# A change to a kernel

A Trainium2 kernel in Tile for eight cores. Each change is traced through the code before it is run; then its result is given, and at the end why.

## The inputs

From the reference program:

~~~python
D_MODEL = 1024
BATCH = 1
SEQ = 256
DEPTH = 2
DEC_BATCH = 1
DEC_SEQ = 256
PAST_LEN = 128
GRID_W = 64
HEAD_DIM = 64
A_HEADS = D_MODEL // 256
A_V_DIM = 2 * HEAD_DIM
A_WIDTH = A_HEADS * A_V_DIM
B_HEADS = D_MODEL // 128
B_WIDTH = B_HEADS * HEAD_DIM
AB_IN = 3 * A_WIDTH + 3 * B_WIDTH
C_HEADS = D_MODEL // HEAD_DIM
C_KV_HEADS = C_HEADS // 4
C_GROUP = C_HEADS // C_KV_HEADS
C_IN = (C_HEADS + 2 * C_KV_HEADS) * HEAD_DIM
ROPE_AXIS_DIM = HEAD_DIM // 2
ROPE_THETA = 10000.0
NA_ROWS_MAX = 8
NA_COLS = 16
Q_BLOCK = 128
D_FF = 2816
NORM_EPS = 1e-6
N_EVEN = (DEPTH + 1) // 2
N_ODD = DEPTH // 2
kernel_name = 'hybrid_diff_na_axial_gqa_macaron_encoder'
~~~

The reference program's inputs, by name, type and shape, before any split over the cores:

~~~text
x_prompt: bfloat16 [1, 256, 1024]
x_sample: bfloat16 [1, 256, 1024]
ffn1_norm: bfloat16 [2, 1024]
ffn1_w_gate: bfloat16 [2, 1024, 2816]
ffn1_w_up: bfloat16 [2, 1024, 2816]
ffn1_w_down: bfloat16 [2, 2816, 1024]
mix_norm: bfloat16 [2, 1024]
ab_w_in: bfloat16 [1, 1024, 3072]
ab_w_out: bfloat16 [1, 1024, 1024]
a_q_norm: bfloat16 [1, 64]
a_k_norm: bfloat16 [1, 64]
a_lambda_q1: bfloat16 [1, 64]
a_lambda_k1: bfloat16 [1, 64]
a_lambda_q2: bfloat16 [1, 64]
a_lambda_k2: bfloat16 [1, 64]
a_sub_norm: bfloat16 [1, 128]
b_q_norm: bfloat16 [1, 64]
b_k_norm: bfloat16 [1, 64]
b_rpb: bfloat16 [1, 8, 15, 31]
c_w_in: bfloat16 [1, 1024, 1536]
c_w_out: bfloat16 [1, 1024, 1024]
c_q_norm: bfloat16 [1, 64]
c_k_norm: bfloat16 [1, 64]
ffn2_norm: bfloat16 [2, 1024]
ffn2_w_gate: bfloat16 [2, 1024, 2816]
ffn2_w_up: bfloat16 [2, 1024, 2816]
ffn2_w_down: bfloat16 [2, 2816, 1024]
final_norm: bfloat16 [2, 1024]
~~~

## The kernel

This version passes the check below.

~~~python
import math
from contextlib import ExitStack
import ml_dtypes
import numpy as np
import concourse.bass as bass
from concourse import mybir
BF = mybir.dt.bfloat16
H16 = mybir.dt.float16
F32 = mybir.dt.float32
F32R = mybir.dt.float32r
ALU = mybir.AluOpType
ACTF = mybir.ActivationFunctionType
AX = mybir.AxisListType
ENG = mybir.EngineType
GROUPS = [list(range(8))]
D, T, NK, TOK = 1024, 256, 8, 32
FF = 352
EPS = 1e-6
ALL = ("core_a", "core_b", "hbm")
KT = [(0, 128), (128, 128), (256, 96)]
def input_shard_spec():
    return {
        "ffn1_w_gate": (None, None, ALL),
        "ffn1_w_up": (None, None, ALL),
        "ffn1_w_down": (None, ALL, None),
        "ffn2_w_gate": (None, None, ALL),
        "ffn2_w_up": (None, None, ALL),
        "ffn2_w_down": (None, ALL, None),
        "b_rpb": (None, ALL, None, None),
        "c_w_out": (None, ALL, None),
    }
def _tables():
    ident = np.eye(128, dtype=np.float32)
    ones = np.full((128, 128), 1.0 / D, np.float32)
    blk = np.zeros((128, 128), np.float32)
    blk[:64, :64] = 1.0 / 64
    blk[64:, 64:] = 1.0 / 64
    ones128 = np.full((128, 128), 1.0 / 128, np.float32)
    rot = np.zeros((128, 128), np.float32)
    for m in range(128):
        if m % 32 < 16:
            rot[m + 16, m] = -1.0
        else:
            rot[m - 16, m] = 1.0
    c = np.arange(64)
    start = np.clip(c - 8, 0, 48)
    win = (c[None, :] >= start[:, None]) & (c[None, :] < start[:, None] + 16)
    m01 = np.tile(win.astype(np.float32), (2, 1))
    mneg = np.where(m01 > 0, 0.0, -1e30).astype(np.float32)
    mats = np.concatenate([ones, blk, ones128, rot, m01, mneg], axis=1)
    t = np.arange(T)
    p = np.arange(128)
    d = p % 64
    inv = (10000.0 ** (-np.arange(0, 32, 2, dtype=np.float32) / 32)).astype(np.float32)
    pos = np.where((d // 32 == 0)[:, None], (t // 64)[None, :], (t % 64)[None, :]).astype(np.float32)
    ang = pos * inv[d % 16][:, None]
    cs = np.concatenate([np.cos(ang), np.sin(ang)], axis=1)
    alibi = np.zeros((8, 128, T), np.float32)
    for r in range(8):
        slope = 2.0 ** (-8.0 * (r // 2 + 1) / 4)
        q = (r % 2) * 128 + np.arange(128)
        alibi[r] = -slope * np.abs(q[:, None] - t[None, :])
    bf = ml_dtypes.bfloat16
    ids = np.concatenate([ident.astype(bf).view(np.uint16), ident.astype(np.float16).view(np.uint16)], axis=1).view(bf)
    late = np.concatenate([mats, cs], axis=1).astype(np.float32)
    return ids, late, alibi.astype(bf)
def kernel(tc, ins, outs):
    nc = tc.nc
    ids_np, late_np, alibi_np = _tables()
    ids_d = nc.inline_tensor(ids_np, name="ids")
    late_d = nc.inline_tensor(late_np, name="latec")
    alibi_d = nc.inline_tensor(alibi_np, name="alibi")
    es = ExitStack()
    with es:
        es.enter_context(tc.manual_schedule(engines={ENG.PE, ENG.Activation, ENG.DVE, ENG.SP}))
        wp = es.enter_context(tc.sbuf_pool(name="wp", bufs=1))
        sb = es.enter_context(tc.sbuf_pool(name="sb", bufs=1))
        ps = es.enter_context(tc.psum_pool(name="ps", bufs=1))
        dr = es.enter_context(tc.tile_pool(name="dr", bufs=1, space=bass.MemoryType.DRAM))
        def psum(shape, tag, dt=F32):
            return ps.tile(shape, dt, name=tag, tag=tag, bufs={"gu": 3, "dn": 4, "ms": 1}[tag])
        nc.scalar.preload_act_table_set("natural_log_exp_and_others")
        xnames = ("x_prompt", "x_sample")
        x_tok = [sb.tile([128, 2, D], BF, name=f"xtok{s}", tag=f"part{s}") for s in range(2)]
        x_own = [sb.tile([TOK, D], BF, name=f"xown{s}", tag=f"u{s + 1}") for s in range(2)]
        def load_x(s):
            nc.sync.dma_start(out=x_tok[s][:], in_=ins[xnames[s]][0, :, :].rearrange("(i p) d -> p i d", p=128))
        load_x(0)
        load_x(1)
        ids = wp.tile([128, 256], BF, name="ids_sb")
        nc.scalar.dma_start(out=ids[:], in_=ids_d[:, :])
        ident, id16 = ids[:, 0:128], ids[:, 128:256].bitcast(H16)
        grow1 = wp.tile([16, 128], BF, name="grow1")
        nc.scalar.dma_start(out=grow1[:], in_=ins["ffn1_norm"][:, :].rearrange("l (k p) -> (l k) p", p=128))
        wgu, wdn = {}, {}
        NW = NK * 2 * FF + 3 * D
        def ffn_views(t):
            return t[:, 0 : NK * 2 * FF].rearrange("p (k c) -> p k c", k=NK), t[:, NK * 2 * FF : NW].rearrange("p (k c) -> p k c", k=3)
        pending = []
        def pump(n, after):
            for i in range(min(n, len(pending))):
                dma = pending.pop(0)()
                if i == 0:
                    tc.add_manual_dep(dma.ins, after.ins.name, mybir.DependencyInfo(mybir.DependencyClass.Sync, mybir.DependencyReason.DATA), reason="weights keep off the exchanges")
        def load_ffn(t, f, l, parts=1, put=lambda f: f()):
            g, d = ffn_views(t)
            step = NK // parts
            for a in range(parts):
                sl = slice(a * step, (a + 1) * step)
                for j, nm in enumerate(("gate", "up")):
                    src = ins[f"ffn{f}_w_{nm}"][l, :, :].rearrange("(k p) c -> p k c", p=128)
                    put(lambda src=src, sl=sl, j=j: nc.sync.dma_start(out=g[:, sl, j * FF : (j + 1) * FF], in_=src[:, sl, :]))
            src = ins[f"ffn{f}_w_down"][l, :, :]
            put(lambda: nc.sync.dma_start(out=d[:, 0:2, :], in_=src[0:256, :].rearrange("(k p) c -> p k c", p=128)))
            put(lambda: nc.sync.dma_start(out=d[0:96, 2, :], in_=src[256:352, :]))
            wgu[f, l], wdn[f, l] = g, d
        stg = wp.tile([128, NW], BF, name="stg", tag="stg")
        big = wp.tile([128, NW], F32R, name="big", tag="big")
        load_ffn(stg, 1, 0, parts=4)
        sg_, sd_ = ffn_views(stg)
        bg_, bd_ = ffn_views(big)
        wgu[1, 0], wdn[1, 0] = bg_, bd_
        latec = wp.tile([128, 640 + 512], F32, name="latec_sb")
        nc.sync.dma_start(out=latec[:], in_=late_d[:, :])
        cs = latec[:, 640:].rearrange("p (a t) -> p a t", a=2)
        matb = wp.tile([128, 256], BF, name="matb")
        nc.gpsimd.tensor_copy(matb[:], latec[:, 384:640])
        rot, m01, mneg = matb[:, 0:128], matb[:, 128:192], matb[:, 192:256]
        matr = wp.tile([128, 384], F32R, name="matr")
        nc.gpsimd.tensor_copy(matr[:], latec[:, 0:384])
        ones, blk, ones128 = (matr[:, i * 128 : (i + 1) * 128] for i in range(3))
        pid_sp = nc.sync.partition_id()
        pid_dv = nc.vector.partition_id()
        par_dv = pid_dv % 2
        for s in range(2):
            nc.sync.dma_start(out=x_own[s][:], in_=ins[xnames[s]][0, bass.ds(pid_sp * TOK, TOK), :])
        head_sp = (pid_sp // 2) * 128
        pid64 = pid_sp * 64
        wab = wp.tile([128, NK, 576], BF, name="wab")
        abw = ins["ab_w_in"][0, :, :].rearrange("(k p) c -> p k c", p=128)
        alibi = wp.tile([128, T], BF, name="alibi_sb")
        wabo = wp.tile([128, 2, D], BF, name="wabo")
        nc.gpsimd.memset(wabo[0:64, 1, :], 0.0)
        def load_ab():
            for dst, off, n in ((0, head_sp, 128), (128, head_sp + 512, 128), (448, pid64 + 1536, 64), (512, pid64 + 2048, 64), (256, head_sp + 1024, 128), (384, pid64 + 2560, 64)):
                nc.sync.dma_start(out=wab[:, :, dst : dst + n], in_=abw[:, :, bass.ds(off, n)])
            nc.sync.dma_start(out=alibi[:], in_=alibi_d[bass.ds(pid_sp, 1), :, :].rearrange("o p t -> (o p) t"))
            nc.sync.dma_start(out=wabo[:, 0, :], in_=ins["ab_w_out"][0, bass.ds(head_sp, 128), :])
            nc.sync.dma_start(out=wabo[64:128, 1, :], in_=ins["ab_w_out"][0, bass.ds(pid64 + 512, 64), :])
        late = {}
        def load_late():
            t = wp.tile([128, 2 * NW], BF, name="late", tag="big")
            o = NW
            wc = t[:, o : o + NK * 320].rearrange("p (k c) -> p k c", k=NK)
            o += NK * 320
            cw = ins["c_w_in"][0, :, :].rearrange("(k p) c -> p k c", p=128)
            hk = (pid_sp // 2) * 64
            for dst, off, n in ((0, pid_sp * 128, 128), (128, hk + 1024, 64), (192, hk + 1024, 64), (256, hk + 1280, 64)):
                pending.append(lambda dst=dst, off=off, n=n: nc.sync.dma_start(out=wc[:, :, dst : dst + n], in_=cw[:, :, bass.ds(off, n)]))
            late["wc"] = wc
            late["wco"] = t[:, o : o + D]
            pending.append(lambda: nc.sync.dma_start(out=late["wco"], in_=ins["c_w_out"][0, :, :]))
            load_ffn(t[:, 0:NW], 2, 1, parts=4, put=pending.append)
        grow2 = wp.tile([80, 128], BF, name="grow2")
        nc.gpsimd.memset(grow2[:], 0.0)
        def load_gains():
            for i, nm in enumerate(("mix_norm", "ffn2_norm", "final_norm")):
                nc.sync.dma_start(out=grow2[i * 16 : (i + 1) * 16, :], in_=ins[nm][:, :].rearrange("l (k p) -> (l k) p", p=128))
            for i, nm in enumerate(("a_q_norm", "a_k_norm", "b_q_norm", "b_k_norm", "c_q_norm", "c_k_norm")):
                nc.sync.dma_start(out=grow2[48 + i : 49 + i, :].rearrange("a (j c) -> a j c", j=2), in_=ins[nm][:, :].unsqueeze(1).to_broadcast([1, 2, 64]))
            nc.sync.dma_start(out=grow2[54:55, :], in_=ins["a_sub_norm"][:, :])
        epst = wp.tile([128, 1], F32, name="epst")
        nc.vector.memset(epst[:], EPS)
        onet = wp.tile([128, 1], F32, name="onet")
        nc.vector.memset(onet[:], 1.0)
        gains = wp.tile([128, 96], F32, name="gains")
        gq = wp.tile([128, 4], F32, name="gq")
        def make_gains(g, c0, n):
            gp = psum([128, n], "ms", BF)
            nc.tensor.transpose(gp[:], g[:], ident[0:n, 0:n])
            nc.vector.tensor_copy(gains[:, c0 : c0 + n], gp[:])
        def make_gq():
            nc.vector.tensor_scalar(gq[:, 0:1], gains[:, 64:65], 0.125, None, ALU.mult)
            nc.vector.tensor_scalar(gq[:, 1:2], gains[:, 66:67], 0.125, None, ALU.mult)
            nc.vector.tensor_scalar(gq[:, 2:3], gains[:, 68:69], 0.125, None, ALU.mult)
            nc.vector.tensor_scalar(gq[:, 3:4], gains[:, 70:71], 0.8, None, ALU.mult)
        def gcol(kind, l):
            return {"ffn1": 0, "mix": 16, "ffn2": 32, "final": 48}[kind] + l * 8
        def gain(kind, l):
            c0 = gcol(kind, l)
            return gains[:, c0 : c0 + 8].unsqueeze(2).to_broadcast([128, 8, TOK])
        neglam = wp.tile([128, 1], F32, name="neglam")
        bbias = wp.tile([128, 2, 256], BF, name="bbias")
        def load_params():
            rp = wp.tile([7, 128], BF, name="rp")
            nc.gpsimd.memset(rp[:], 0.0)
            nc.sync.dma_start(out=rp[:, 49:80], in_=ins["b_rpb"][0, 0, 4:11, :])
            rpd = dr.tile([7, 64 * 128], BF, name="rpd")
            nc.sync.dma_start(out=rpd[:, :].rearrange("r (c n) -> r c n", c=64), in_=rp[:, :].unsqueeze(1).to_broadcast([7, 64, 128]))
            lamr = wp.tile([128, 4, 64], BF, name="lamr")
            for i, nm in enumerate(("a_lambda_q1", "a_lambda_k1", "a_lambda_q2", "a_lambda_k2")):
                nc.sync.dma_start(out=lamr[:, i, :], in_=ins[nm][:, :].to_broadcast([128, 64]))
            braw = wp.tile([128, 2, 4, 64], BF, name="braw")
            base = rpd[:, :]
            for i in range(2):
                for q2 in range(2):
                    src = bass.AP(tensor=base.tensor, offset=base.offset + (3 - 2 * i - q2) * 8192 + 64, ap=[[127, 64], [8192, 4], [1, 64]])
                    nc.sync.dma_start(out=braw[q2 * 64 : (q2 + 1) * 64, i, :, :], in_=src)
            return lamr, braw
        def make_params(lamr, braw):
            lamp = wp.tile([128, 2, 64], F32, name="lamp")
            lams = wp.tile([128, 2], F32, name="lams")
            for i in range(2):
                nc.vector.tensor_tensor(lamp[:, i, :], lamr[:, 2 * i, :], lamr[:, 2 * i + 1, :], ALU.mult)
            nc.vector.tensor_reduce(lams[:], lamp[:], AX.X, ALU.add)
            lame = wp.tile([128, 2], F32, name="lame")
            nc.scalar.activation(lame[:], lams[:], ACTF.Exp)
            nc.vector.scalar_tensor_tensor(neglam[:], lame[:, 1:2], -0.2, lame[:, 0:1], ALU.add, ALU.subtract)
            btmp = wp.tile([128, 8, 64], BF, name="btmp")
            nc.vector.tensor_tensor(btmp[:], braw[:].rearrange("p i r c -> p (i r) c"), m01.unsqueeze(1).to_broadcast([128, 8, 64]), ALU.mult)
            nc.vector.tensor_tensor(bbias[:].rearrange("p i (r c) -> p (i r) c", c=64), btmp[:], mneg.unsqueeze(1).to_broadcast([128, 8, 64]), ALU.add)
        def zeros(shape, nm, dt=H16):
            z = wp.tile(shape, dt, name=nm)
            nc.gpsimd.memset(z[:], 0.0)
            return z
        xs = [None, None]
        def make_x(s):
            xp = psum([128, NK, TOK], "ms", BF)
            for k in range(NK):
                nc.tensor.transpose(xp[:, k, :], x_own[s][:, k * 128 : (k + 1) * 128], ident[0:TOK, 0:TOK])
            x = sb.tile([128, NK, TOK], F32, name=f"x{s}", bufs=2)
            nc.vector.tensor_copy(x[:], xp[:])
            xs[s] = x
        def rsqrt(out, p):
            nc.scalar.activation(out, p, ACTF.Ln, bias=epst[:])
            nc.scalar.activation(out, out, ACTF.Exp, scale=-0.5)
        def first_h(s):
            ssq = sb.tile([128, 2], F32, name=f"ssq{s}")
            junk = sb.tile([128, 2, D], BF, name="junk", tag="hV")
            for i in range(2):
                nc.scalar.activation(junk[:, i, :], x_tok[s][:, i, :], ACTF.Square, accum_out=ssq[:, i : i + 1])
            r = sb.tile([128, 2], F32, name=f"r1{s}")
            nc.scalar.activation(r[:], ssq[:], ACTF.Ln, bias=epst[:], scale=1.0 / D)
            nc.scalar.activation(r[:], r[:], ACTF.Exp, scale=-0.5)
            dg = sb.tile([128, 2, 2, 128], H16, name=f"dg{s}")
            for i in range(2):
                nc.vector.tensor_scalar(dg[:, i, 0, :], ident, r[:, i : i + 1], None, ALU.mult)
                nc.vector.scalar_tensor_tensor(dg[:, i, 1, :], ident, r[:, i : i + 1], dg[:, i, 0, :], ALU.mult, ALU.subtract)
            yield
            hT = sb.tile([128, NK, T], F32R, name=f"hT{s}r", tag=f"hT{s}")
            g0 = gcol("ffn1", 0)
            for b in range(4):
                p = psum([128, 2, T], "dn")
                n = 0
                for kk in range(2):
                    k = 2 * b + kk
                    for i in range(2):
                        for hl in range(2):
                            nc.tensor.matmul(p[:, kk, i * 128 : (i + 1) * 128], x_tok[s][:, i, k * 128 : (k + 1) * 128], dg[:, i, hl, :], start=n == 0, stop=n == 7, skip_group_check=True)
                            n += 1
                if b % 2 == 0:
                    nc.vector.tensor_tensor(hT[:, 2 * b : 2 * b + 2, :], p[:], gains[:, g0 + 2 * b : g0 + 2 * b + 2].unsqueeze(2).to_broadcast([128, 2, T]), ALU.mult)
                else:
                    for kk in range(2):
                        k = 2 * b + kk
                        nc.scalar.activation(hT[:, k, :], p[:, kk, :], ACTF.Copy, scale=gains[:, g0 + k : g0 + k + 1])
            return hT
        def bc(r):
            return r.unsqueeze(1).to_broadcast([128, NK, TOK])
        def mean_sq(sq, n, s):
            p = psum([128, n, NK, TOK], "ms")
            nc.tensor.matmul(p[:].rearrange("p n k t -> p (n k t)"), ones, sq[:].rearrange("p n k t -> p (n k t)"), start=True, stop=True)
            ss = sb.tile([128, n, TOK], F32, name=f"ss{s}{n}")
            nc.vector.tensor_reduce(ss[:], p[:].rearrange("p n k t -> p n t k"), AX.X, ALU.add)
            return ss
        def norm(x, kind, l, s, dt=H16):
            sq = sb.tile([128, 1, NK, TOK], F32R, name=f"sq{s}")
            nc.scalar.activation(sq[:, 0], x[:], ACTF.Square)
            xg = sb.tile([128, NK, TOK], F32, name=f"xg{s}")
            nc.vector.tensor_tensor(xg[:], x[:], gain(kind, l), ALU.mult)
            yield
            ss = mean_sq(sq, 1, s)
            r = sb.tile([128, TOK], F32, name=f"r{s}")
            rsqrt(r[:], ss[:, 0])
            if dt == "hl":
                h32 = sb.tile([128, NK, TOK], F32, name=f"h32{s}")
                nc.vector.tensor_tensor(h32[:], xg[:], bc(r[:]), ALU.mult)
                h = sb.tile([128, 2, NK, TOK], H16, name=f"hhl{s}")
                nc.scalar.copy(h[:, 0], h32[:])
                nc.vector.tensor_tensor(h[:, 1], h32[:], h[:, 0], ALU.subtract)
                return h
            h = sb.tile([128, NK, TOK], dt, name=f"h{s}{dt}")
            nc.vector.tensor_tensor(h[:], xg[:], bc(r[:]), ALU.mult)
            return h
        def norm_twice(x, s):
            sq = sb.tile([128, 2, NK, TOK], F32R, name="sq2")
            nc.scalar.activation(sq[:, 0], x[:], ACTF.Square)
            xg = sb.tile([128, NK, TOK], F32, name=f"xg{s}")
            nc.vector.tensor_tensor(xg[:], x[:], gain("final", 0), ALU.mult)
            nc.scalar.activation(sq[:, 1], xg[:], ACTF.Square)
            xgg = sb.tile([128, NK, TOK], F32, name="xgg")
            nc.vector.tensor_tensor(xgg[:], xg[:], gain("ffn1", 1), ALU.mult)
            yield
            ss = mean_sq(sq, 2, s)
            r = sb.tile([128, 3, TOK], F32, name=f"r3{s}")
            nc.scalar.activation(r[:, 0], ss[:, 0], ACTF.Ln, bias=epst[:])
            nc.scalar.activation(r[:, 1], r[:, 0], ACTF.Exp, scale=-1.0)
            nc.vector.tensor_tensor(r[:, 2], r[:, 1], ss[:, 1], ALU.mult)
            nc.scalar.activation(r[:, 0], r[:, 0], ACTF.Exp, scale=-0.5)
            rsqrt(r[:, 2], r[:, 2])
            nc.vector.tensor_tensor(r[:, 2], r[:, 2], r[:, 0], ALU.mult)
            h = sb.tile([128, NK, TOK], H16, name=f"h{s}{H16}")
            nc.vector.tensor_tensor(h[:], xgg[:], bc(r[:, 2]), ALU.mult)
            y = sb.tile([128, NK, TOK], F32, name=f"x{s}", bufs=2)
            nc.vector.tensor_tensor(y[:], xg[:], bc(r[:, 0]), ALU.mult)
            xs[s] = y
            return h
        def allgather(h, s, hl=False):
            n = NK * (2 if hl else 1)
            hT = sb.tile([128, 8, n, TOK], H16, name=f"hT{s}_{n}", tag=f"hT{s}")
            src = h[:].rearrange("p a k t -> p (a k) t") if hl else h[:]
            with tc.collective(replica_groups=GROUPS, shared_outs=[hT[:]], sems=1, stream=f"ag{s}") as cc:
                inc = cc.remote_dma_broadcast_einops(hT[:], src, remote_sem=cc.sems[0], repeat="R p k t -> S p R k t")
                cc.wait_inc(cc.sems[0], inc, acquire=[hT[:]])
            return hT
        def exchange(part, s):
            got = sb.tile([128, 8, NK * TOK], part.dtype, name=f"got{s}{part.dtype}", tag=f"hT{s}")
            with tc.collective(replica_groups=GROUPS, shared_outs=[got[:]], shared_ins=[part[:]], sems=1, stream=f"rs{s}") as cc:
                inc = cc.remote_dma_broadcast_einops(got[:], part[:], remote_sem=cc.sems[0], rearrange="R p S f -> S p R f")
                cc.wait_inc(cc.sems[0], inc, acquire=[got[:]])
            return got
        def summed(got):
            if got.dtype == F32:
                for n in (4, 2):
                    nc.vector.tensor_tensor(got[:, 0:n, :], got[:, 0:n, :], got[:, n : 2 * n, :], ALU.add)
                nc.vector.tensor_tensor(got[:, 0, :], got[:, 0, :], got[:, 1, :], ALU.add)
                return got[:, 0, :]
            p = psum([128, NK * TOK], "ms")
            for r in range(8):
                nc.tensor.matmul(p[:], id16, got[:, r, :], start=r == 0, stop=r == 7)
            return p[:]
        def residual(s, d, coef):
            x = sb.tile([128, NK, TOK], F32, name=f"x{s}", bufs=2)
            nc.vector.scalar_tensor_tensor(x[:].rearrange("p k t -> p (k t)"), d, coef, xs[s][:].rearrange("p k t -> p (k t)"), ALU.mult, ALU.add)
            xs[s] = x
        def evacuate(part, pt, j):
            o = part[:].rearrange("p s (k t) -> p k s t", t=TOK)[:, 2 * j : 2 * j + 2, :, :]
            i = pt[:].rearrange("p k (s t) -> p k s t", t=TOK)
            for k in range(2):
                if j % 2 == 0:
                    nc.vector.tensor_copy(o[:, k], i[:, k])
                else:
                    nc.scalar.copy(o[:, k], i[:, k])
        def down(s, kparts, dt=H16):
            part = sb.tile([128, 8, NK * TOK], dt, name=f"part{s}{dt}", tag=f"part{s}")
            pts = [psum([128, 2, T], "dn") for _ in range(4)]
            n = len(kparts)
            for ki, (w, mv) in enumerate(kparts):
                for m in range(NK):
                    nc.tensor.matmul(pts[m // 2][:, m % 2, :], w[:, m * 128 : (m + 1) * 128], mv, start=ki == 0 and m % 2 == 0, stop=ki == n - 1, skip_group_check=True)
                    if ki == n - 1 and m % 2 == 1:
                        evacuate(part, pts[m // 2], m // 2)
            return part
        last = [None]
        def swish(s, tiles, first):
            ths, sgs, gts = {}, {}, {}
            for i, p in tiles:
                w = KT[i][1]
                ths[i] = sb.tile([128, T], F32, name=f"th{s}_{i}", tag=f"th{s}_{i}")
                last[0] = nc.scalar.activation(ths[i][0:w, :], p[0:w, 0, :], ACTF.Exp, scale=-1.0)
            for i, p in tiles:
                w = KT[i][1]
                nc.vector.tensor_scalar(ths[i][0:w, :], ths[i][0:w, :], 1e18, None, ALU.min)
            for i, p in tiles:
                w = KT[i][1]
                nc.scalar.activation(ths[i][0:w, :], ths[i][0:w, :], ACTF.Ln, bias=onet[0:w, :])
                nc.scalar.activation(ths[i][0:w, :], ths[i][0:w, :], ACTF.Exp, scale=-1.0)
            for i, p in tiles:
                w = KT[i][1]
                sg = ths[i]
                nc.vector.tensor_tensor(sg[0:w, :], ths[i][0:w, :], p[0:w, 0, :], ALU.mult)
                dt = F32R if first else H16
                gt = sb.tile([128, T], dt, name=f"gt{s}_{i}{dt}", tag=f"gt{s}_{i}")
                if first:
                    nc.vector.tensor_tensor(gt[0:w, :], sg[0:w, :], p[0:w, 1, :], ALU.mult)
                else:
                    nc.vector.scalar_tensor_tensor(gt[0:w, :], sg[0:w, :], 0.0625, p[0:w, 1, :], ALU.mult, ALU.mult)
                gts[i] = gt
            return gts
        def ffn(s, hT, f, l, out):
            g, dn = wgu[f, l], wdn[f, l]
            first = (f, l) == (1, 0)
            gts = {}
            def mv(k):
                return hT[:, k, :] if first else hT[:, :, k, :]
            def gu(i):
                c0, w = KT[i]
                p = psum([128, 2, T], "gu")
                for j in range(2):
                    for k in range(NK):
                        nc.tensor.matmul(p[0:w, j, :], g[:, k, j * FF + c0 : j * FF + c0 + w], mv(k), start=k == 0, stop=k == NK - 1)
                return p
            for i in range(2):
                gts.update(swish(s, [(i, gu(i))], first))
            if not (first and s == 0):
                pump(4, last[0])
            yield
            p = gu(2)
            yield
            gts.update(swish(s, [(2, p)], first))
            kparts = [(dn[0:w, i, :], gts[i][0:w, :]) for i, (c0, w) in enumerate(KT)]
            part = down(s, kparts, F32 if first else H16)
            out.append((part, 0.5 if first else 8.0))
        def token_major(s, hT):
            hV = sb.tile([128, NK, T], H16, name=f"hV{s}", tag="hV")
            for a in range(2):
                dst = hV[:, 4 * a : 4 * a + 4, :].rearrange("p k (r t) -> p k r t", t=TOK)
                src = hT[:].rearrange("p r k t -> p k r t")[:, 4 * a : 4 * a + 4]
                nc.vector.tensor_copy(dst, src)
            return hV
        def softmax_prob(sp, n, nm):
            tg = {"A": "0", "B": "1", "C": nm[-1]}[nm[0]] + nm[1]
            mx = sb.tile([128, n], F32, name=f"mx{nm}", tag=f"mx{tg}")
            nc.vector.tensor_reduce(mx[:], sp, AX.X, ALU.max, negate=True)
            P = sb.tile([128, n, T], H16, name=f"P{nm}", tag=f"P{tg}")
            den = sb.tile([128, n], F32, name=f"den{nm}", tag=f"den{tg}")
            for i in range(n):
                nc.scalar.activation(P[:, i, :], sp[:, i, :], ACTF.Exp, bias=mx[:, i : i + 1], accum_out=den[:, i : i + 1])
            rd = sb.tile([128, n], F32, name=f"rd{nm}", tag=f"rd{tg}")
            nc.vector.reciprocal(rd[:], den[:])
            return P, rd
        def head_rstd(p, n, nm):
            w = n * T
            flat = p[:].rearrange("p a t -> p (a t)")
            tg = nm[0].replace("c", "a")
            sq = sb.tile([128, w], F32R, name=f"hsq{nm}", tag="hsq" + tg)
            nc.scalar.activation(sq[:], flat, ACTF.Square)
            ss = psum([128, w], "dn")
            nc.tensor.matmul(ss[:], blk, sq[:], start=True, stop=True)
            r = sb.tile([128, n, T], F32, name=f"hr{nm}", tag="hr" + tg)
            rsqrt(r[:].rearrange("p a t -> p (a t)"), ss[:])
            return r
        def mix_ab(s, hT, out):
            pa = psum([128, 2, T], "gu")
            for j in range(2):
                for k in range(2 * NK):
                    nc.tensor.matmul(pa[:, j, :], wab[:, k % NK, j * 128 : (j + 1) * 128], hT[:, :, k, :], start=k == 0, stop=k == 2 * NK - 1)
            yield
            pump(4, last[0])
            pb = psum([128, 1, T], "gu")
            for k in range(2 * NK):
                nc.tensor.matmul(pb[:, 0, :], wab[:, k % NK, 448:576], hT[:, :, k, :], start=k == 0, stop=k == 2 * NK - 1)
            yield
            hV = token_major(s, hT)
            pv = psum([128, 2, 192], "gu")
            for i in range(2):
                for k in range(NK):
                    nc.tensor.matmul(pv[:, i, :], hV[:, k, i * 128 : (i + 1) * 128], wab[:, k, 256:448], start=k == 0, stop=k == NK - 1)
            yield
            ra = head_rstd(pa, 2, f"a{s}")
            rb = head_rstd(pb, 1, f"b{s}")
            dyn = bass.ds(par_dv * 128, 128)
            for c in range(2):
                cs_ = slice(c * 64, c * 64 + 64)
                nc.vector.scalar_tensor_tensor(qzA[cs_, c, :], pa[cs_, 0, dyn], gq[cs_, 0:1], ra[cs_, 0, dyn], ALU.mult, ALU.mult)
            kA = sb.tile([128, T], F32, name="kA")
            nc.vector.scalar_tensor_tensor(kA[:], pa[:, 1, :], gains[:, 65:66], ra[:, 1, :], ALU.mult, ALU.mult)
            kB = sb.tile([128, T], F32, name="kB")
            nc.vector.scalar_tensor_tensor(kB[:], pb[:, 0, :], gains[:, 67:68], rb[:, 0, :], ALU.mult, ALU.mult)
            nc.vector.scalar_tensor_tensor(qzB[64:128, :], pb[0:64, 0, :], gq[0:64, 1:2], rb[0:64, 0, :], ALU.mult, ALU.mult)
            v = sb.tile([128, 2, 192], H16, name=f"v{s}")
            pump(4, nc.scalar.copy(v[:], pv[:]))
            sA = psum([128, 2, T], "dn")
            for c in range(2):
                nc.tensor.matmul(sA[:, c, :], qzA[:, c, :], kA[:], start=c == 0, stop=False, skip_group_check=True)
            for c in range(2):
                nc.tensor.matmul(sA[:, c, :], ident, alibi[:], start=False, stop=True, skip_group_check=True)
            sB = psum([128, 2, T], "dn")
            for i in range(2):
                nc.tensor.matmul(sB[:, i, :], qzB[:, i * 128 : (i + 1) * 128], kB[:], start=i == 0, stop=False, skip_group_check=True)
            for i in range(2):
                nc.tensor.matmul(sB[:, i, :], ident, bbias[:, i, :], start=False, stop=True, skip_group_check=True)
            PA, rdA = softmax_prob(sA, 2, f"A{s}")
            c1 = sb.tile([128, 1], F32, name=f"c1{s}")
            nc.vector.tensor_tensor(c1[:], rdA[:, 1:2], neglam[:], ALU.mult)
            t1 = sb.tile([128, T], F32, name="t1")
            nc.vector.tensor_scalar(t1[:], PA[:, 1, :], c1[:], None, ALU.mult)
            at = sb.tile([128, T], H16, name=f"at{s}")
            nc.vector.scalar_tensor_tensor(at[:], PA[:, 0, :], rdA[:, 0:1], t1[:], ALU.mult, ALU.add)
            PB, rdB = softmax_prob(sB, 2, f"B{s}")
            for i in range(2):
                nc.vector.tensor_scalar(PB[:, i, :], PB[:, i, :], rdB[:, i : i + 1], None, ALU.mult)
            yield
            tp = psum([128, 2, 384], "dn", H16)
            for kt in range(2):
                nc.tensor.transpose(tp[:, kt, 0:128], at[:, kt * 128 : (kt + 1) * 128], id16)
                for i in range(2):
                    nc.tensor.transpose(tp[:, kt, 128 + i * 128 : 256 + i * 128], PB[:, i, kt * 128 : (kt + 1) * 128], id16)
            pT = sb.tile([128, 2, 384], H16, name=f"pT{s}", tag=f"pTc{s}0")
            nc.vector.tensor_copy(pT[:, 0, :], tp[:, 0, :])
            nc.scalar.copy(pT[:, 1, :], tp[:, 1, :])
            oA = psum([128, 128], "dn")
            for kt in range(2):
                nc.tensor.matmul(oA[:], v[:, kt, 0:128], pT[:, kt, 0:128], start=kt == 0, stop=kt == 1)
            oB = psum([128, T], "dn")
            for kt in range(2):
                nc.tensor.matmul(oB[:], v[:, kt, 64:192], pT[:, kt, 128:384], start=kt == 0, stop=kt == 1)
            sq = sb.tile([128, 128], F32R, name="osq")
            nc.scalar.activation(sq[:], oA[:], ACTF.Square)
            nc.scalar.copy(bT[s][64:128, :], oB[64:128, :])
            so = psum([128, 128], "ms")
            nc.tensor.matmul(so[:], ones128, sq[:], start=True, stop=True)
            ro = sb.tile([128, 128], F32, name="ro")
            rsqrt(ro[:], so[:])
            nc.vector.scalar_tensor_tensor(aT[s][:, dyn], oA[:], gq[:, 3:4], ro[:], ALU.mult, ALU.mult)
            out.append((down(s, [(wabo[:, 1, :], bT[s][:]), (wabo[:, 0, :], aT[s][:])]), 1.0))
        def mix_c(s, hT, out):
            wc, wco = late["wc"], late["wco"]
            pq = psum([128, 2, T], "gu")
            for j in range(2):
                for k in range(NK):
                    nc.tensor.matmul(pq[:, j, :], wc[:, k, j * 128 : (j + 1) * 128], hT[:, :, k, :], start=k == 0, stop=k == NK - 1)
            yield
            hV = token_major(s, hT)
            yield
            pv = psum([128, 2, 64], "gu")
            for i in range(2):
                for k in range(NK):
                    nc.tensor.matmul(pv[:, i, :], hV[:, k, i * 128 : (i + 1) * 128], wc[:, k, 256:320], start=k == 0, stop=k == NK - 1)
            yield
            r = head_rstd(pq, 2, f"c{s}")
            qg = sb.tile([128, 2, T], H16, name="qg")
            nc.scalar.activation(qg[:, 0, :], pq[:, 0, :], ACTF.Copy, scale=gq[:, 2:3])
            nc.scalar.activation(qg[:, 1, :], pq[:, 1, :], ACTF.Copy, scale=gains[:, 69:70])
            pr = psum([128, 2, T], "dn")
            nc.tensor.matmul(pr[:].rearrange("p a t -> p (a t)"), rot, qg[:].rearrange("p a t -> p (a t)"), start=True, stop=True)
            u1 = sb.tile([128, 2, T], F32, name="u1")
            nc.vector.tensor_tensor(u1[:], qg[:], cs[:, 0, :].unsqueeze(1).to_broadcast([128, 2, T]), ALU.mult)
            u2 = sb.tile([128, 2, T], F32, name="u2")
            nc.vector.tensor_tensor(u2[:], pr[:], cs[:, 1, :].unsqueeze(1).to_broadcast([128, 2, T]), ALU.mult)
            nc.vector.tensor_tensor(u1[:], u1[:], u2[:], ALU.add)
            kC = sb.tile([128, T], H16, name="kC")
            nc.vector.tensor_tensor(kC[:], u1[:, 1, :], r[:, 1, :], ALU.mult)
            for hd in range(2):
                hs = slice(hd * 64, hd * 64 + 64)
                nc.vector.tensor_tensor(qzC[s][hs, hd, :], u1[hs, 0, :], r[hs, 0, :], ALU.mult)
                nc.scalar.copy(vz[s][:, :, hd, hs], pv[:])
            Ps = []
            for hd in range(2):
                S = psum([128, 2, T], "dn")
                for i in range(2):
                    nc.tensor.matmul(S[:, i, :], qzC[s][:, hd, i * 128 : (i + 1) * 128], kC[:], start=True, stop=True)
                P, rd = softmax_prob(S, 2, f"C{s}{hd}")
                for i in range(2):
                    nc.vector.tensor_scalar(P[:, i, :], P[:, i, :], rd[:, i : i + 1], None, ALU.mult)
                Ps.append(P)
            yield
            tps = []
            for hd in range(2):
                tp = psum([128, 2, T], "dn", H16)
                for kt in range(2):
                    for i in range(2):
                        nc.tensor.transpose(tp[:, kt, i * 128 : (i + 1) * 128], Ps[hd][:, i, kt * 128 : (kt + 1) * 128], id16)
                pT = sb.tile([128, 2, T], H16, name=f"pTc{s}{hd}", tag=f"pTc{s}{hd}")
                nc.vector.tensor_copy(pT[:, 0, :], tp[:, 0, :])
                nc.scalar.copy(pT[:, 1, :], tp[:, 1, :])
                tps.append(pT)
            oT = sb.tile([128, T], H16, name=f"oT{s}")
            o = psum([128, T], "dn")
            for n, (hd, kt) in enumerate(((0, 0), (0, 1), (1, 0), (1, 1))):
                nc.tensor.matmul(o[:], vz[s][:, kt, hd, :], tps[hd][:, kt, :], start=n == 0, stop=n == 3)
            nc.scalar.copy(oT[:], o[:])
            out.append((down(s, [(wco, oT[:])]), 1.0))
        def finish(s):
            y = yield from norm(xs[s], "final", 1, s, BF)
            yp = psum([TOK, NK, 128], "gu", BF)
            for k in range(NK):
                nc.tensor.transpose(yp[:, k, :], y[:, k, :], ident)
            ys = sb.tile([TOK, D], BF, name=f"ys{s}")
            nc.vector.tensor_copy(ys[:, 0:512], yp[:].rearrange("t k d -> t (k d)")[:, 0:512])
            nc.scalar.copy(ys[:, 512:1024], yp[:].rearrange("t k d -> t (k d)")[:, 512:1024])
            yo = wp.tile([TOK, 8, D], BF, name=f"yo{s}", tag=("stg", "w11")[s])
            with tc.collective(replica_groups=GROUPS, shared_outs=[yo[:]], sems=1, stream=f"ag{s}") as cc:
                inc = cc.remote_dma_broadcast_einops(yo[:], ys[:], remote_sem=cc.sems[0], repeat="R t d -> S t R d")
                cc.wait_inc(cc.sems[0], inc, acquire=[yo[:]])
            nc.sync.dma_start(out=outs[s][0, :, :].rearrange("(r t) d -> t r d", t=TOK), in_=yo[:])
        STAGES = [("ffn1", 0), ("mix", 0), ("ffn2", 0), ("ffn1", 1), ("mix", 1), ("ffn2", 1)]
        def stream(s):
            hT = yield from first_h(s)
            yield
            for n, (stage, l) in enumerate(STAGES):
                out = []
                if stage == "mix":
                    yield from (mix_ab if l == 0 else mix_c)(s, hT, out)
                else:
                    yield from ffn(s, hT, int(stage[3]), l, out)
                part, coef = out[0]
                got = exchange(part, s)
                hook(s, n)
                yield
                residual(s, summed(got), coef)
                if n == 5:
                    yield from finish(s)
                    return
                nxt, nl = STAGES[n + 1]
                hl = (nxt, nl) == ("mix", 0)
                if (stage, l) == ("ffn2", 0):
                    h = yield from norm_twice(xs[s], s)
                else:
                    h = yield from norm(xs[s], nxt, nl, s, "hl" if hl else H16)
                hT = allgather(h, s, hl=hl)
                yield
        def hook(s, n):
            if (s, n) == (0, 0):
                pass
            if (s, n) == (1, 0):
                load_late()
                make_params(*praw)
        aT = [zeros([128, T], f"aT{s}") for s in range(2)]
        bT = [zeros([128, T], f"bT{s}") for s in range(2)]
        qzA = zeros([128, 2, 128], "qzA", F32)
        qzB = zeros([128, T], "qzB", F32)
        qzC = [zeros([128, 2, T], f"qzC{s}") for s in range(2)]
        vz = [zeros([128, 2, 2, 128], f"vz{s}") for s in range(2)]
        def conv(a, pool=False):
            sl = slice(2 * a, 2 * a + 2)
            if pool:
                nc.gpsimd.tensor_copy(bg_[:, sl, :], sg_[:, sl, :])
            else:
                nc.vector.tensor_copy(bg_[:, sl, 0:FF], sg_[:, sl, 0:FF])
                nc.scalar.copy(bg_[:, sl, FF : 2 * FF], sg_[:, sl, FF : 2 * FF])
        load_gains()
        load_ab()
        make_gains(grow1, 0, 16)
        streams = [stream(0), stream(1)]
        def run(order):
            for c in order:
                next(streams[int(c)], None)
        run("01")
        conv(0)
        conv(1)
        run("0")
        conv(2, pool=True)
        conv(3, pool=True)
        nc.gpsimd.tensor_copy(bd_[:, 0:2, :], sd_[:, 0:2, :])
        nc.gpsimd.tensor_copy(bd_[0:96, 2, :], sd_[0:96, 2, :])
        run("1")
        w11 = wp.tile([128, NW], BF, name="w11", tag="w11")
        stg2 = wp.tile([128, NW], BF, name="stg2", tag="stg")
        praw = load_params()
        load_ffn(stg2, 2, 0, parts=4, put=pending.append)
        load_ffn(w11, 1, 1, parts=4, put=pending.append)
        run("000")
        make_gains(grow2, 16, 80)
        make_gq()
        for s in range(2):
            make_x(s)
        run("10101")
        F = "0101010101"
        MIX = "0101" + "00" + "111" + "0" + "1" + "00" + "1"
        run(MIX + F + F + MIX + F + "11")
~~~

## The check

Each version is built for the chip and then run in the instruction-level simulator with its race detector on. The run must end, and the outputs must be finite and agree with the reference within bounds. A version can fail by a data race, a semaphore race, a deadlock, NaN or inf, wrong values, a read of memory that it has not written, or a refusal by the build. The simulator fills memory that was never written with NaN and refuses most reads of bytes that still belong to an earlier tile. Tile gives a tile its slot at its first write; tiles of one tag take their slots in the order in which the code first writes them, while other ready work may be reordered; a deadlock over slots is found when the kernel is built. The race detector takes semaphore waits and drains, with what follows from them, as order. Queue order serves between TensorE's matmuls and transposes, except in the row-tile case below; on another engine it does not order a compute instruction's write after an earlier compute instruction's read, whatever the distance. It also counts as data races, when nothing orders them, two engines on one PSUM bank and 32-partition quadrant, reads included; two matmuls from different row tiles of one tiling mode into one bank and quadrant; and two Pool instructions in which different Q7 cores both read or both write the same 16 partitions, the cores being counted from each operand's start partition. A wait on an engine's compute instruction covers its earlier compute instructions. Most reads of SBUF or PSUM bytes last written under another tensor's name are refused, padding included.

## Change 1, to the kernel above

~~~diff
--- before.py
+++ after.py
@@ -400,11 +400,12 @@
                     for k in range(NK):
                         nc.tensor.matmul(p[0:w, j, :], g[:, k, j * FF + c0 : j * FF + c0 + w], mv(k), start=k == 0, stop=k == NK - 1)
                 return p
-            for i in range(2):
-                gts.update(swish(s, [(i, gu(i))], first))
+            gts.update(swish(s, [(0, gu(0))], first))
+            p = gu(1)
+            yield
+            gts.update(swish(s, [(1, p)], first))
             if not (first and s == 0):
                 pump(4, last[0])
-            yield
             p = gu(2)
             yield
             gts.update(swish(s, [(2, p)], first))
@@ -446,19 +447,18 @@
                 for k in range(2 * NK):
                     nc.tensor.matmul(pa[:, j, :], wab[:, k % NK, j * 128 : (j + 1) * 128], hT[:, :, k, :], start=k == 0, stop=k == 2 * NK - 1)
             yield
-            pump(4, last[0])
             pb = psum([128, 1, T], "gu")
             for k in range(2 * NK):
                 nc.tensor.matmul(pb[:, 0, :], wab[:, k % NK, 448:576], hT[:, :, k, :], start=k == 0, stop=k == 2 * NK - 1)
-            yield
             hV = token_major(s, hT)
+            ra = head_rstd(pa, 2, f"a{s}")
+            yield
             pv = psum([128, 2, 192], "gu")
             for i in range(2):
                 for k in range(NK):
                     nc.tensor.matmul(pv[:, i, :], hV[:, k, i * 128 : (i + 1) * 128], wab[:, k, 256:448], start=k == 0, stop=k == NK - 1)
-            yield
-            ra = head_rstd(pa, 2, f"a{s}")
             rb = head_rstd(pb, 1, f"b{s}")
+            yield
             dyn = bass.ds(par_dv * 128, 128)
             for c in range(2):
                 cs_ = slice(c * 64, c * 64 + 64)
@@ -480,6 +480,7 @@
                 nc.tensor.matmul(sB[:, i, :], qzB[:, i * 128 : (i + 1) * 128], kB[:], start=i == 0, stop=False, skip_group_check=True)
             for i in range(2):
                 nc.tensor.matmul(sB[:, i, :], ident, bbias[:, i, :], start=False, stop=True, skip_group_check=True)
+            yield
             PA, rdA = softmax_prob(sA, 2, f"A{s}")
             c1 = sb.tile([128, 1], F32, name=f"c1{s}")
             nc.vector.tensor_tensor(c1[:], rdA[:, 1:2], neglam[:], ALU.mult)
@@ -508,6 +509,7 @@
             sq = sb.tile([128, 128], F32R, name="osq")
             nc.scalar.activation(sq[:], oA[:], ACTF.Square)
             nc.scalar.copy(bT[s][64:128, :], oB[64:128, :])
+            yield
             so = psum([128, 128], "ms")
             nc.tensor.matmul(so[:], ones128, sq[:], start=True, stop=True)
             ro = sb.tile([128, 128], F32, name="ro")
@@ -522,13 +524,13 @@
                     nc.tensor.matmul(pq[:, j, :], wc[:, k, j * 128 : (j + 1) * 128], hT[:, :, k, :], start=k == 0, stop=k == NK - 1)
             yield
             hV = token_major(s, hT)
+            r = head_rstd(pq, 2, f"c{s}")
             yield
             pv = psum([128, 2, 64], "gu")
             for i in range(2):
                 for k in range(NK):
                     nc.tensor.matmul(pv[:, i, :], hV[:, k, i * 128 : (i + 1) * 128], wc[:, k, 256:320], start=k == 0, stop=k == NK - 1)
             yield
-            r = head_rstd(pq, 2, f"c{s}")
             qg = sb.tile([128, 2, T], H16, name="qg")
             nc.scalar.activation(qg[:, 0, :], pq[:, 0, :], ACTF.Copy, scale=gq[:, 2:3])
             nc.scalar.activation(qg[:, 1, :], pq[:, 1, :], ACTF.Copy, scale=gains[:, 69:70])
@@ -545,11 +547,15 @@
                 hs = slice(hd * 64, hd * 64 + 64)
                 nc.vector.tensor_tensor(qzC[s][hs, hd, :], u1[hs, 0, :], r[hs, 0, :], ALU.mult)
                 nc.scalar.copy(vz[s][:, :, hd, hs], pv[:])
-            Ps = []
+            Ps, Ss = [], []
             for hd in range(2):
                 S = psum([128, 2, T], "dn")
                 for i in range(2):
                     nc.tensor.matmul(S[:, i, :], qzC[s][:, hd, i * 128 : (i + 1) * 128], kC[:], start=True, stop=True)
+                Ss.append(S)
+            yield
+            for hd in range(2):
+                S = Ss[hd]
                 P, rd = softmax_prob(S, 2, f"C{s}{hd}")
                 for i in range(2):
                     nc.vector.tensor_scalar(P[:, i, :], P[:, i, :], rd[:, i : i + 1], None, ALU.mult)
@@ -565,6 +571,7 @@
                 nc.vector.tensor_copy(pT[:, 0, :], tp[:, 0, :])
                 nc.scalar.copy(pT[:, 1, :], tp[:, 1, :])
                 tps.append(pT)
+            yield
             oT = sb.tile([128, T], H16, name=f"oT{s}")
             o = psum([128, T], "dn")
             for n, (hd, kt) in enumerate(((0, 0), (0, 1), (1, 0), (1, 1))):
@@ -657,5 +664,5 @@
             make_x(s)
         run("10101")
         F = "0101010101"
-        MIX = "0101" + "00" + "111" + "0" + "1" + "00" + "1"
+        MIX = "00100101" + "0101" + "11" + "01011"
         run(MIX + F + F + MIX + F + "11")
~~~

### Trace

1. The hunks in order.
 - ffn: `gu(0)` and its swish stay in segment 1, and `p = gu(1)` now ends segment 1. Its swish, the `pump(4, last[0])` and `gu(2)` form segment 2. Tags gu, th, gt and the list `pending` are touched; there are still two yields.
 - mix_ab, first part: `pump(4, last[0])` is removed. `ra` moves beside `token_major`, `rb` sits beside pv, and the yields move. Tags gu, dn, hsqa, hra, hsqb, hrb, hV.
 - mix_ab, second part: a yield before `softmax_prob(sA...)`; sA and sB (dn) live across it.
 - mix_ab, third part: a yield before `so`; oA (dn) and osq live across it.
 - mix_c: `r` moves up; the score tiles are collected in `Ss` and a yield follows; another yield comes before `oT`.
 - MIX becomes "00100101" + "0101" + "11" + "01011".

2. Does the schedule string still drive each stream to its end? mix_ab now yields six times, plus three in `stream`, so a mix stage takes 9 steps; mix_c also takes 9. MIX holds nine 0s (5+2+0+2) and ten 1s (3+2+2+3). Stream 0 needs 9+5+5+9+5 = 33 and gets 33. Stream 1 starts two steps behind and needs 35; it gets 10+5+5+10+5+2 = 37. The two surplus calls are `next(streams[int(c)], None)` on a finished generator, which returns None.

3. The trip order of the first MIX, with M1..M9 the mix segments and 1A8, 1A9 the two leftover steps of stream 1: 0M1, 0M2, 1A8, 0M3, 0M4, 1A9, 0M5, 1M1, 0M6, 1M2, 0M7, 1M3, 1M4, 1M5, 0M8, 1M6, 0M9, 1M7, 1M8. Then F: 0F1, 1M9, 0F2, 1F1, 0F3, 1F2, 0F4, 1F3, 0F5, 1F4. Second F: 0G1, 1F5, 0G2, 1G1, 0G3, 1G2, 0G4, 1G3, 0G5, 1G4. Second MIX: 0C1, 0C2, 1G5, 0C3, 0C4, 1C1, 0C5, 1C2, 0C6, 1C3, 0C7, 1C4, 1C5, 1C6, 0C8, 1C7, 0C9, 1C8, 1C9. Last F: 0H1, 1H1, 0H2, 1H2 and so on.

4. Could the three gu slots lock? pa0, pb0 and pv0 fill three slots in 0M1 to 0M3. All are last read in 0M4 (qzA, kA, qzB, `nc.scalar.copy(v[:], pv[:])`), before pa1 in 1M1. In the last F, 0H1 leaves gu(1) of stream 0 live and 1H1 takes two more, making three. gu(0) of stream 0 was freed by its own swish in 0H1, and 0H2 runs swish 1 before its `gu(2)`. No writer waits for a later line.

5. Could the four dn slots lock? 0M4 holds sA and sB, freed by the softmax of 0M5. 0M6 uses tp, oA and oB, and only oA crosses the yield. 1M2 adds one `ss`, freed by its Ln. In 0M7 the `down` call needs four slots, and its fourth may be oA's. oA is last read by the `aT` line, which stands before `down` and depends only on `so` and `ro`. In mix_c two S tiles cross into 0C5 while 1C1 takes only gu. It closes.

6. Do the one-slot SBUF tags shared by both streams cross? hra is written in 0M2 and last read in 0M4; 1M2 comes later. hsqb: 0M3, then 1M3. hrb: 0M3 to 0M4, then 1M3. hV: 0M2 to 0M3, then 1M2. osq: 0M6 to 0M7, then 1M6. In the second MIX, hra runs 0C2 to 0C4, then 1C2; hV runs 0C2 to 0C3, then 1C2. `qg`, `u1`, `u2` and `kC` of stream 0 are last read in 0C4, before 1C4. Every reuse follows the last reader in program order.

7. The new operands: `Ss[hd]` is the same PSUM tile read by VectorE and ScalarE, which the Trainium skill's PSUM page allows. The moved head_rstd calls keep their operands. Nothing here is new to the hardware.

8. The removed pump is next: which weight loads does it no longer issue? `pending` receives `load_ffn(stg2, 2, 0, parts=4, ...)`, which is 4×2 gate and up loads plus 2 down loads, 10 in all (items 1–10). `load_ffn(w11, 1, 1, ...)` adds items 11–20. At `hook(1, 0)`, `load_late()` appends four wc loads (21–24), wco (25), and the ten loads of ffn2 layer 1 (26–35). Nothing outside `pump` empties the list.

9. The passing code first, as calibration. ffn1 layer 0, stream 1: 4. mix_ab: two pumps per stream, giving 20. ffn2 layer 0: 28. ffn1 layer 1: 32, then 35. All 35 are issued before the last ffn2.

10. The changed code by hand. Stream 1, ffn1 layer 0: items 1–4. 0M4: 5–8. 1M4: 9–12. stg2 needs item 8 before 0F1 and item 10 before 0F3, and 12 have been issued, so those reads are covered. 0F2: 13–16. 1F2: 17–20. w11 needs item 18 before 0G1 and item 20 before 0G3, and 1F2 precedes 0G1, so both are covered. 0G2: 21–24, which is all of wc. 1G2: 25–28, which is wco and three loads of ffn2 layer 1. 0C1 reads wc and 0C7 reads wco, both issued.

11. What issues items 29–35? mix_c holds no pump. The next pump is in ffn after `swish(s, [(1, p)], first)`, which is segment 0H2. The first consumer is 0H1: `gu(0)` loops j over gate and up and k over 0..7, reading `g[:, k, j * FF + c0 : ...]`. With parts=4 and step 2, item 26 is gate k 0–1, item 27 is up k 0–1, item 28 is gate k 2–3. So at j=0, k=4 the matmul reads `late` columns starting at 4·704 = 2816, which no DMA has written under that tile. In the same segment `gu(1)` reads the same unfilled rows. Items 29–32 come only in 0H2 and 33–35 in 1H2, after these reads in program order.

12. Could a dependency make the matmul wait for the later DMA? Tile derives order from the accesses already traced. A DMA traced after the read is a write after a read, so it waits for the matmul and not the reverse. The matmul therefore reads first.

13. What lies in those bytes? `late` is `wp.tile([128, 2 * NW], BF, name="late", tag="big")`, in the slot of `big`. Columns 0 to 5632 of `late` cover bytes of `bg_`, written by `conv` under the name `big`. They still belong to the earlier tile, so the simulator refuses the read.

14. Weighing: slots, shared tags and step counts close, so no build deadlock precedes. The shortfall is fixed by counting at trace time, 28 loads issued against 35 needed, so it arises on every schedule. The forecast is a refused read at the first `gu(0)` of the second ffn2, from weights in `late` not yet loaded.

Verdict before the run: it reads memory that it has not written, or goes out of bounds (chance of passing: 3 in 100).

### Result

The version read memory that it had not written, or went out of bounds.

~~~text
concourse.bass_interp.WorkerFailure: Worker process crashed during simulation: 1 (exit code 1), 2 (exit code 1), 3 (exit code 1), 4 (exit code 1), 7 (exit code 1), 8 (exit code 1)
Worker 1 raised RuntimeError: Attempt to read data for sbuf tensor late_629 (id: 78) accessed memory that's potentially conflicting with
- big_119 (line 118, id: 13)
(The other workers' errors are in this exception's `raised`, and on stderr.)
~~~

## Trying a fix

Step 11 found this fault: `late_629` is the ffn2 layer 1 weight tile, read where `big_119` still owns the bytes, as 28 of 35 loads are issued. Deleting `pump(4, last[0])` from mix_ab lost two pumps; restoring it before `pb` supplies the seven, keeping every moved segment.

~~~diff
--- before.py
+++ after.py
@@ -448,4 +448,5 @@
                     nc.tensor.matmul(pa[:, j, :], wab[:, k % NK, j * 128 : (j + 1) * 128], hT[:, :, k, :], start=k == 0, stop=k == 2 * NK - 1)
             yield
+            pump(4, last[0])
             pb = psum([128, 1, T], "gu")
             for k in range(2 * NK):
~~~

The issued loads now count 4, 8, 12, 16, 20 by 1M4, 24 and 28 in 0F2 and 1F2, then 32 and 35 in 0G2 and 1G2, all before 0C1. Item 21, the first write of `late`, still follows every read of `big`. No tile or yield is added. The remaining risk is a fault of the new interleaving that the refused read hid; the slots and shared tags close when recounted, so passing is likely. Chance of passing: 88 in 100.

The patched version passed the check.

The pass confirms that the missing loads caused the refusal and that the new segments hold once all 35 are issued; the patched version was not run on a chip. It cures the fault and gives up only the removal of that pump, so its DMAs again stand in the code between the matmuls of `pa` and `pb`. By the code, the remaining `mix_ab` pump could take `pump(8, ...)` instead, which no run tested.

## Why change 1 failed

The rule that decides the case is the check's: most reads of bytes that still belong to an earlier tile are refused. Before the change, two pumps per stream in `mix_ab` protected these lines, because all the loads were then issued before the last ffn2. Nothing else tied the reader to them. By the code a chip would be harmed too (not run): the matmul would multiply leftover float32 bytes read as bf16 weights.

The trace in hindsight. Steps 10, 11 and 13 decided it and hold: the count of issued loads, the first operand without its load in 0H1, and the pair of tiles in one slot. Step 12 holds as program order: the later loads are writes after the read. The refused run shows that no slot deadlock at build preceded the fault, and the pass of the patched version bears out steps 4 to 6 on slots and shared tags. The message does not name the matmul, so the exact k stays an inference.

To carry over. When a reordering removes or moves a call that also drains a queue of deferred loads, count the loads issued against the loads queued at each first consumer, in program order. Include a consumer that reads before its own stage's drain.
